# A change to a kernel

A Trainium2 kernel in raw Bass. Each change is traced through the code before it is run; then its result is given, and at the end why.

## The inputs

From the reference program:

~~~python
D_MODEL = 1024
BATCH = 1
SEQ = 2048
DEPTH = 1
POOL_WIDTH = D_MODEL // 4
POOL_GROUPS = 4
POOL_GDIM = POOL_WIDTH // POOL_GROUPS
POOL_WINDOWS = (2, 4, 8, 16)
HEAD_DIM = 128
ATTN_WIDTH = D_MODEL - POOL_WIDTH
N_HEADS = ATTN_WIDTH // HEAD_DIM
N_KV_HEADS = 2
KV_WIDTH = N_KV_HEADS * HEAD_DIM
IDX_HEADS = 8
IDX_DIM = 64
TOPK_MAX = 256
QBLK = 128
ROPE_THETA = 500000.0
ROPE_DIM = HEAD_DIM // 4
IDX_ROPE_DIM = IDX_DIM // 4
N_EXPERTS = 32
TOP_K = 4
D_FF = D_MODEL
SWIGLU_LIMIT = 7.0
SWIGLU_ALPHA = 1.702
ALPHA_RES = (2.0 * DEPTH) ** 0.25
BETA_INIT = (8.0 * DEPTH) ** -0.25
LN_EPS = 1e-5
NEG_INF = -1e30
OFF_POOL = 0
OFF_Q = OFF_POOL + POOL_WIDTH
OFF_K = OFF_Q + ATTN_WIDTH
OFF_V = OFF_K + KV_WIDTH
OFF_IQ = OFF_V + KV_WIDTH
OFF_IK = OFF_IQ + IDX_HEADS * IDX_DIM
OFF_IW = OFF_IK + IDX_DIM
IN_WIDTH = OFF_IW + IDX_HEADS
kernel_name = "hymba_pool_dsa_moe_deepnorm"
~~~

The reference program's inputs, by name, type and shape:

~~~text
x: float32 [1, 2048, 1024]
positions: int32 [1, 2048]
ln_in_g: float32 [1024]
ln_in_b: float32 [1024]
w_in: float32 [1, 1024, 2120]
w_pool: float32 [1, 4, 64, 64]
pool_scale: float32 [1, 256]
w_out: float32 [1, 1024, 1024]
ln1_g: float32 [1, 1024]
ln1_b: float32 [1, 1024]
w_router: float32 [1, 1024, 32]
b_router: float32 [1, 32]
w_gate_up: float32 [1, 32, 1024, 2048]
b_gate_up: float32 [1, 32, 2048]
w_down: float32 [1, 32, 1024, 1024]
b_down: float32 [1, 32, 1024]
ln2_g: float32 [1, 1024]
ln2_b: float32 [1, 1024]
~~~

## The kernel

This version passes the check below. Parts that the changes do not touch are left out, as marked.

~~~python
from contextlib import ExitStack
import numpy as np
import concourse.bass as bass
from concourse import mybir
F32 = mybir.dt.float32
F32R = mybir.dt.float32r
I32 = mybir.dt.int32
U32 = mybir.dt.uint32
BF16 = mybir.dt.bfloat16
ALU = mybir.AluOpType
ACT = mybir.ActivationFunctionType
AX = mybir.AxisListType.X
P = 128
SEQ = 2048
D = 1024
TILES = SEQ // P
KD = D // P
POOL_W, POOL_GROUPS = D // 4, 4
POOL_G = POOL_W // POOL_GROUPS
WINDOWS = (2, 4, 8, 16)
HEAD = 128
HEADS = (D - POOL_W) // HEAD
KV = 2
# ... lines 24 to 30 stand in the diff
EXPERTS, TOP_E, FF = 32, 4, D
LIMIT, SWI_ALPHA = 7.0, 1.702
ALPHA_RES = 2.0 ** 0.25
# ... lines 34 to 42 left out
BANK = 512
NQI = HEADS + IDX_H * IDX_D // P
ROT = (HEADS + KV) * HEAD
ROWS = 3 * P
GRAIN = 16
WIDTHS = tuple(range(ROWS, 2 * P - 17, -GRAIN))
REST = 64
VISITS = 64
SHORT = WIDTHS.index(2 * P + REST)
MAX_VISITS = EXPERTS + SEQ * TOP_E // ROWS
# ... lines 53 to 59 left out
def project_stage(nc, A, S, D_):
# ... lines 61 to 63 left out
    BITS, RELUS, ACCS = 32, 4, 3
    GAPS = 16
    CLEARS = 12
    SHARE = (MAX_VISITS - EXPERTS) * ROWS // CLEARS
# ... lines 68 to 74 stand in the diff
    chunk0 = [sum(chunks[:s]) for s in range(len(SCORED) + 1)]
    def schedule():
        score_at, bits_at, done_at = [], {t: [] for t in range(TILES + 1)}, []
        now, left = 0, SLICE
        for s, b in enumerate(SCORED):
# ... lines 80 to 86 left out
            bit, pick = s_keys[s] * 1.045 + 900, s_keys[s] * 6.8 + 1000
            done = 0
            while done <= BITS:
                cost = bit if done < BITS else pick
# ... lines 91 to 93 left out
                left -= cost
                if bits_at[now] and bits_at[now][-1][0] == s:
                    bits_at[now][-1][2] = done + 1
                else:
                    bits_at[now].append([s, done, done + 1])
# ... lines 99 to 105 stand in the diff
        todo = {gap: [] for gap in range(GAPS)}
        if t:
            for g in range(4):
                todo[3 + g].append(("turn_q", t - 1, g))
        if t + 1 < TILES:
            todo[8].append(("turn_h", t + 1, 0))
            todo[10].append(("turn_h", t + 1, 1))
        if t in score_at:
            s = score_at.index(t)
            gap = GAPS - 1 - 4 * chunks[s]
# ... lines 116 to 124 left out
    with ExitStack() as ctx:
        def sb(name, shape, dt=F32):
            return ctx.enter_context(nc.sbuf_tensor(name, shape, dt))
        def sem(name):
            return ctx.enter_context(nc.semaphore(name))
        w_in = sb("w_in_sb", [P, KD, IN_W])
        x_in = sb("x_in", [P, 2, D])
# ... lines 132 to 134 left out
        gain = sb("gain_in", [P, D])
        bias = sb("bias_in", [P, D])
# ... lines 137 to 145 left out
        prod = sb("rope_prod", [P, 4, (HEADS + KV) * NF + (IDX_H + 1) * NFI])
        zeros = sb("zeros", [P, P])
        iw_now = sb("iw_now", [P, 2, IDX_H])
        small = sb("small1", [P, 24])
        stats, mean_var = small[:, 0:12], small[:, 12:14]
# ... lines 151 to 158 stand in the diff
        iw_turned = sb("iw_turned_e", [P, CUTS, 2])
        w_sum = sb("w_sum_e", [P, CUTS, 2, CUT])
        acc = ctx.enter_context(nc.psum_tensor("proj_acc", [P, ACCS, BANK], F32))
        tr = ctx.enter_context(nc.psum_tensor("proj_tr", [P, 2, 4, P], F32))
        pair = ctx.enter_context(nc.psum_tensor("pair_e", [P, 2, BANK], F32))
        total = ctx.enter_context(nc.psum_tensor("total_e", [P, BANK], F32))
        s_const = sem("p_const")
        s_bits = sem("p_bits")
        s_win = [sem(f"p_win{n}") for n in range(5)]
        s_x = [sem("p_x0"), sem("p_x1")]
        s_var = sem("p_var")
# ... lines 170 to 175 stand in the diff
        s_tq = sem("p_tq")
        s_qi = sem("p_qi")
        s_pj = sem("p_pj")
        s_pjf = sem("p_pjf")
# ... lines 180 to 188 left out
        s_sc = sem("p_sc")
# ... lines 190 to 194 left out
        with nc.Block() as block:
            @block.sync
            def _(sp):
                def load_x(t):
# ... lines 199 to 202 left out
                    sp.dma_start(x_in[:, slot], D_["x"][t * P:(t + 1) * P, :]).then_inc(s_x[slot], 16)
                def load_queries(s):
# ... lines 205 to 211 left out
                    for c in range(IDX_H // 2):
                        sp.dma_start(iw_turned[c * CUT:(c + 1) * CUT],
                                     D_["iw"][b * P:(b + 1) * P, 2 * c:2 * c + 2].rearrange(
                                         "(g q) j -> q g j", q=CUT),
                                     allow_slow_non_contiguous=True).then_inc(s_iw, 16)
# ... lines 217 to 223 stand in the diff
                sp.dma_start(bias[:], A["ln_in_b"].partition_broadcast(P)).then_inc(s_const, 16)
                sp.dma_start(inv_f[:], A["inv_freq"].partition_broadcast(P)).then_inc(s_const, 16)
                sp.dma_start(pos_i[:], A["positions"].rearrange("b (t p) -> p (b t)", p=P),
                             allow_slow_non_contiguous=True).then_inc(s_const, 16)
                for n, (c0, width) in enumerate(CHUNKS):
# ... lines 229 to 238 left out
                stored = 0
                for t in range(TILES):
                    sp.wait_ge(s_h, t + 1)
                    sp.dma_start(D_["h"][t * P:(t + 1) * P, :], x_in[:, t % 2]).then_inc(s_hst[t % 2], 16)
# ... lines 243 to 253 left out
                for n in range(2):
                    sp.wait_ge(s_hst[n], 8 * TILES)
                    sp.wait_ge(s_mst[n], 16 * len(SEARCHED[n::2]))
                sp.wait_ge(s_early, 16 * TOPK // P + 1)
            @block.gpsimd
            def _(pool):
# ... lines 260 to 265 left out
                                            iw_turned[:].rearrange("p g j -> p (g j)").unsqueeze(2).broadcast_to(shape),
                                            ALU.mult).then_inc(s_wd, 1)
# ... lines 268 to 279 stand in the diff
                nc.gpsimd.memset(same_row[:], 0.0)
                for b in range(TOPK // P):
                    nc.gpsimd.memset(causal[b][:], 0.0)
                pool.drain()
                nc.gpsimd.affine_select(out=S["ident"][:], in_=S["ident"][:], compare_op=ALU.not_equal,
                                        fill=1.0, base=0, pattern=[[-1, P]], channel_multiplier=1
# ... lines 286 to 291 left out
                for b in range(TOPK // P):
                    op = nc.gpsimd.affine_select(out=causal[b][:], in_=causal[b][:], compare_op=ALU.is_ge, fill=NEG,
                                                 base=b * P, pattern=[[-1, (b + 1) * P]], channel_multiplier=1)
                op.then_inc(s_early, 1)
# ... lines 296 to 301 stand in the diff
            @block.vector
            def _(dve):
                def angles():
# ... lines 305 to 310 left out
                    for out, quarter in ((sin, 0.0), (cos, 0.25)):
# ... lines 312 to 318 left out
                        for part in (6.28125, float(np.float32(two_pi - 6.28125) // 2 ** -19 * 2 ** -19), None):
                            part = two_pi if part is None else part
# ... lines 321 to 329 left out
                def norm(t):
                    slot = t % 2
                    dve.wait_ge(s_x[slot], 16 * (t // 2 + 1))
                    nc.vector.bn_stats(stats[:, 0:6], x_in[:, slot, 0:512])
                    nc.vector.bn_stats(stats[:, 6:12], x_in[:, slot, 512:1024])
                    dve.drain()
                    nc.vector.bn_aggr(mean_var, stats)
# ... lines 337 to 344 stand in the diff
                    nc.vector.tensor_tensor(x_in[:, slot], x_in[:, slot], bias[:], ALU.add).then_inc(s_h, 1)
                def rotate(t):
# ... lines 347 to 349 left out
                    halves = []
# ... lines 351 to 370 left out
                def search(n, first, last):
                    if first == 0:
                        dve.wait_ge(s_causal, n + 1)
                        if n >= 2:
# ... lines 375 to 381 stand in the diff
                        nc.vector.scalar_tensor_tensor(turn, n_reach, float(TOPK), bit_value[:, i:i + 1],
                                                       ALU.is_lt, ALU.mult)
# ... lines 384 to 403 left out
                dve.wait_ge(s_const, 64)
# ... lines 405 to 421 left out
            def _(pe):
                def turn_h(t, g):
                    pe.wait_ge(s_h, t + 1)
# ... lines 425 to 436 left out
                def index(s, c, i):
                    u = IDX_H * (chunk0[s] + c) + i
                    at, width = c * BANK, min(BANK, s_keys[s] - c * BANK)
                    if c == 0 and i == 0:
                        pe.wait_ge(s_iq, 16 * (s + 1))
                        pe.wait_ge(s_qi, 4 * SCORED[s] + 4)
                    wait(pe, s_relu, u)
                    for g, j in UNITS[i:i + 2]:
                        rows = slice(IDX_D * j, IDX_D * (j + 1))
                        nc.tensor.matmul(pair[:, j, 0:width], iq[rows, g], S["ikT"][rows, at:at + width],
                                         start=True, stop=True).then_inc(s_idx, 1)
                def weigh_units(s, c, i):
# ... lines 449 to 452 left out
                    if i == 0:
                        wait(pe, s_sc, chunk0[s] + c)
# ... lines 455 to 459 left out
                do = {"turn_h": turn_h, "turn_q": turn_q, "pair": index, "weigh": weigh_units}
# ... lines 461 to 481 left out
            def _(act):
                def out_of_h(t, g):
# ... lines 484 to 486 left out
                    nc.scalar.activation(hT[:, t % 2, 4 * g:4 * g + 4], tr[:, 0], ACT.Copy).then_inc(s_hT, 1)
                def out_of_q(t, g):
# ... lines 489 to 492 left out
                    if g == 0:
                        nc.scalar.activation(stage[:, slot, 0:4], tr[:, 1], ACT.Copy).then_inc(s_qi, 1)
# ... lines 495 to 498 left out
                    elif g == 2:
                        nc.scalar.activation(
                            stage[:, slot, 6:10].rearrange("p a n -> p (a n)").rearrange(
                                "p (g c q) -> p c g q", g=CUTS, c=4),
                            tr[:, 1].rearrange("p c (g q) -> p c g q", g=CUTS), ACT.Copy).then_inc(s_qi, 1)
                    else:
                        nc.scalar.activation(S["ikT"][:, t * P:(t + 1) * P], tr[:, 1, 0], ACT.Copy).then_inc(s_qi, 1)
# ... lines 506 to 509 left out
                        nc.scalar.dma_start(D_["iw"][t * P:(t + 1) * P, :], iw_now[:, slot]).then_inc(s_iwst[slot], 16)
# ... lines 511 to 513 left out
                        row = EXPERTS * ROWS + t * SHARE
# ... lines 515 to 543 left out
                def out_of_score(s, c, i):
                    if i == 0:
                        return
                    at, width = c * BANK, min(BANK, s_keys[s] - c * BANK)
# ... lines 548 to 554 stand in the diff
                for j, out in enumerate((sin, cos)):
                    act.wait_ge(s_trig, 2)
                    nc.scalar.activation(out[:], out[:], ACT.Sin).then_inc(s_trig, 1)
# ... lines 558 to 569 left out
def attend_stage(nc, A, S, D_):
    SCALE = HEAD ** -0.5
# ... lines 572 to 574 left out
    BITS, SELECT = 32, 5
    PAIRS = IDX_H // 2
    STEPS = PAIRS + 1
    SPAN = BANK // 2
# ... lines 579 to 589 stand in the diff
    loaded = [b < EARLY for b in ORDER]
    n_loaded = [sum(loaded[:k]) for k in range(TILES + 1)]
    halves = [0] + [-(-n // SPAN) for n in s_keys[1:]]
# ... lines 593 to 647 stand in the diff
                do[name](k, *at)
        def gap(head, name, of, *at):
            head = head if head[0] < TILES else None
            if 0 <= of < TILES:
                piece(name, of, *at, head)
            elif head:
                piece("exp", *head)
        def scored(*key):
# ... lines 656 to 668 stand in the diff
            search(k, 0)
            piece("diag", k - 1, 1)
            gap((k, 0), "values", k - 1, 1, 0)
            piece("mix", k - 1, 1)
            scored("values", k - 1, 1, 0)
            piece("logits", k, 1)
# ... lines 675 to 690 left out
            scored("values", k, 0, False)
            piece("logits", k, 4)
            search(k, 4)
            gap((k, 4), "values", k, 0, 1)
            piece("mix", k, 0)
# ... lines 696 to 702 stand in the diff
            piece("tail", k, 1)
            piece("transpose", k - 1, 0)
            piece("tail", k, 2)
            piece("exp", k, 5)
            piece("pool", k)
            piece("tail", k, 3)
# ... lines 709 to 713 left out
    with ExitStack() as ctx:
        def sb(name, shape, dt=F32):
            return ctx.enter_context(nc.sbuf_tensor(name, shape, dt))
        def sem(name):
            return ctx.enter_context(nc.semaphore(name))
# ... lines 719 to 721 left out
        gain = sb("gain_1", [P, D])
        bias = sb("bias_1", [P, D])
        band = sb("band_sb", [P, 2, POOL_GROUPS, P])
        w_pool = sb("w_pool_sb", [P, 2, P])
        pool_scale = sb("pool_scale_sb", [P, 2])
        q = sb("q_blk", [P, 2, HEADS, P])
        iq = sb("iq_blk", [P, NQI - HEADS, P])
# ... lines 729 to 736 stand in the diff
        iw_turned = sb("iw_turned", [P, TILES, CUTS, 2])
        w_sum = sb("w_sum", [P, CUTS, 2, CUT])
        probs = sb("probs", [P, 4, SEQ])
        probsT = sb("probsT", [P, 2, REP, P])
# ... lines 741 to 751 left out
        before = sb("before", [P, P])
# ... lines 753 to 755 left out
        stats, mean_var = small[:, 26:38], small[:, 38:40]
        var_eps, minus_half, rstd, shift = (small[:, j:j + 1] for j in (40, 41, 42, 43))
# ... lines 758 to 769 left out
        chosen = sb("chosen", [P, EXPERTS])
        so_far = S["so_far"]
        def mask_of(k):
            if not loaded[k]:
                return mask[:, SEARCHED.index(ORDER[k]) % 2, 0:keys[k]]
            if keys[k] <= EARLY * P // 2:
                return mask_early[:, (k % 2) * (EARLY * P // 2):(k % 2) * (EARLY * P // 2) + keys[k]]
            return mask_early[:, 0:keys[k]]
        qk = ctx.enter_context(nc.psum_tensor("qk", [P, SEQ], F32))
        idx = ctx.enter_context(nc.psum_tensor("idx", [P, 4, SPAN], F32))
# ... lines 780 to 787 stand in the diff
        s_const = sem("a_const")
        s_weights = sem("a_weights")
# ... lines 790 to 799 left out
        s_sc = sem("a_sc")
# ... lines 801 to 807 left out
        s_pt = sem("a_pt")
        s_pts = sem("a_pts")
# ... lines 810 to 838 left out
        with nc.Block() as block:
            @block.sync
            def _(sp):
                def load_iq(s):
# ... lines 843 to 845 left out
                    else:
                        for n in range(2):
                            sp.wait_ge(S["qi_stored"][n], 8 * TILES)
                    sp.dma_start(iq[:], D_["qi"][b * P:(b + 1) * P, HEADS * P:].rearrange(
                        "p (c n) -> p c n", n=P)).then_inc(s_iq, 16)
                def load_q(k):
                    b = ORDER[k]
                    wait(sp, s_qk, HEADS * (k - 1))
                    sp.wait_ge(S["qi_stored"][b % 2], 8 * TILES if k > 1 else 16 * (b // 2 + 1))
# ... lines 855 to 863 stand in the diff
                                 ).then_inc(s_ml[n_loaded[k] % 2], 16)
                load_q(0)
                load_mask(0)
                load_iq(1)
                for n in range(2):
                    sp.wait_ge(S["iw_stored"][n], 8 * TILES)
# ... lines 870 to 875 left out
                sp.dma_start(band[:], A["band"][:, 1:3]).then_inc(s_const, 16)
                sp.dma_start(band0, A["band"][:, 0]).then_inc(s_const, 16)
                sp.dma_start(pool_scale[:], A["pool_scale"].rearrange("l (c p) -> p (l c)", p=P),
                             allow_slow_non_contiguous=True).then_inc(s_const, 16)
                sp.wait_ge(s_made, 2)
                for g in range(POOL_GROUPS):
                    at = (g % 2) * POOL_G
                    sp.dma_start(w_pool[at:at + POOL_G, g // 2, at:at + POOL_G], A["w_pool"][0, g]
                                 ).then_inc(s_const, 16)
# ... lines 885 to 888 left out
                sp.dma_start(D_["lists"][0:EXPERTS * SEQ, :].rearrange("(p n) o -> p (n o)", p=P),
                             res[:, 0:EXPERTS * SEQ // P].bitcast(I32)).then_inc(s_clear, 16)
                sp.dma_start(D_["lists"][EXPERTS * SEQ:, :].rearrange("(p n) o -> p (n o)", p=P),
                             res[:, 0:TAIL // P].bitcast(I32)).then_inc(s_clear, 16)
                for out, name in ((gain, "ln1_g"), (bias, "ln1_b")):
                    sp.dma_start(out[:], A[name][0].partition_broadcast(P)).then_inc(s_weights, 16)
                def fetch(k):
# ... lines 896 to 912 stand in the diff
                        load_iq(s + 1)
                def transpose(k, n):
                    if n:
                        return
                    b = ORDER[k]
                    sp.wait_ge(s_h1, k + 1)
                    sp.dma_start(D_["h1"][b * P:(b + 1) * P, :], h1[:]).then_inc(s_h1st, 16)
# ... lines 920 to 923 left out
            def _(pool):
# ... lines 925 to 948 left out
                def scored(s):
                    b = SEARCHED[s]
                    pool.wait_ge(s_sc, half0[s + 1])
                    tail = scores[s][:, b * P:(b + 1) * P]
# ... lines 953 to 970 left out
                def norm(k):
# ... lines 972 to 982 left out
                    nc.gpsimd.tensor_tensor(h1[:], h1[:], bias[:], ALU.add).then_inc(s_h1, 1)
# ... lines 984 to 1000 left out
            def _(dve):
                def search(s, first, last):
# ... lines 1003 to 1006 left out
                    row, reach = scores[s], mask[:, s % 2, 0:s_keys[s]]
# ... lines 1008 to 1016 left out
                def select(n):
                    s, m = scores[n], mask[:, n % 2, 0:s_keys[n]]
                    nc.vector.tensor_scalar(m, s, limit, 0.0, ALU.is_gt, ALU.add, accum_out=n_reach)
                    dve.drain()
                    nc.vector.scalar_tensor_tensor(s, s, limit, m, ALU.is_ge, ALU.add)
                    nc.vector.tensor_scalar(n_reach, n_reach, -float(TOPK), None, ALU.add)
                    dve.drain()
                    nc.vector.tensor_scalar(m, s, 1.0, None, ALU.is_equal)
                    dve.drain()
                    nc.vector.tensor_tensor(m[:, 0:1], m[:, 0:1], n_reach, ALU.add)
                    dve.drain()
                    nc.vector.tensor_tensor_scan(m, m, m, 0.0, ALU.add, ALU.add)
                    dve.drain()
                    nc.vector.scalar_tensor_tensor(s, m, 0.0, s, ALU.is_le, ALU.add)
                    dve.drain()
                    nc.vector.tensor_scalar(m, s, 2.0, NEG, ALU.is_lt, ALU.mult).then_inc(s_mask, 1)
                def logits(k, i):
# ... lines 1034 to 1098 left out
            def _(pe):
                last = {}
# ... lines 1101 to 1104 left out
                def index(s, p):
                    h, m = divmod(p, STEPS)
                    u = PAIRS * (half0[s] + h) + m
                    at, width = h * SPAN, min(SPAN, s_keys[s] - h * SPAN)
                    if p == 0:
                        pe.wait_ge(s_iq, 16 * s)
                    if m == 0:
                        wait(pe, s_sc, half0[s] + h)
                    wait(pe, s_relu, u)
                    for g, j in UNITS[2 * m:2 * m + 2]:
                        rows = slice(IDX_D * j, IDX_D * (j + 1))
                        nc.tensor.matmul(idx[:, 3 * j, 0:width], iq[rows, g], S["ikT"][rows, at:at + width],
                                         start=True, stop=True).then_inc(s_idx, 1)
# ... lines 1118 to 1127 left out
                def host(*slot):
# ... lines 1129 to 1133 left out
                def logits(k, i):
# ... lines 1135 to 1158 left out
                def values(k, g, part, head):
# ... lines 1160 to 1213 left out
                def half(k, n, head):
# ... lines 1215 to 1244 left out
                def tail(k, n):
# ... lines 1246 to 1265 left out
            def _(act):
# ... lines 1267 to 1274 left out
                def keep(s, h):
# ... lines 1276 to 1279 left out
                    nc.scalar.activation(scores[s][:, at:at + width], acc[:, 0:width], ACT.Copy).then_inc(s_sc, 1)
                def host(*slot):
                    for s, p in hosted.get(slot, ()):
                        if p % STEPS == PAIRS:
                            keep(s, p // STEPS)
                        else:
                            rectify(s, p)
# ... lines 1287 to 1293 stand in the diff
                    if n >= 4:
                        of = g // 2
                        act.wait_ge(s_pt, pv0[of] + (g % 2 + 1) * (ORDER[of] + 1))
                    if i == 0:
                        wait(act, s_inv, KV * k)
                    nc.scalar.activation(probs[:, n % 4, 0:keys[k]], qk_of(k, i), ACT.Exp,
                                         bias=n_max[:, i:i + 1], scale=SCALE, accum_out=sums[:, i:i + 1]
                                         ).then_inc(s_exp, 1)
                def values(k, g, part, head):
# ... lines 1303 to 1305 left out
                    some = values_part(k, g, part)
                    spot = min(some.start + 2, some.stop) if g or not part else some.stop
                    for c in some:
# ... lines 1309 to 1312 left out
                        nc.scalar.activation(probsT[:, (v0 + c) % 2].rearrange("p a b -> p (a b)"),
                                             turned[:, 0:REP * P], ACT.Copy).then_inc(s_pts, 1)
# ... lines 1315 to 1331 left out
                def pool(k):
                    if k == 0:
                        act.wait_ge(s_const, CONSTS)
# ... lines 1335 to 1340 left out
                def half(k, n, head):
# ... lines 1342 to 1353 left out
                def norm(k):
                    act.wait_ge(s_rstd, k + 1)
                    nc.scalar.activation(h1[:], res[:], ACT.Identity, bias=shift, scale=rstd).then_inc(s_norm, 1)
                def transpose(k, n):
                    act.wait_ge(s_ht, 2 * k + 2 - n)
                    wait(act, s_rl, k)
                    nc.scalar.activation(h1T[:, 4 * n:4 * n + 4].rearrange("p a b -> p (a b)"), (turned, o_acc)[n][:],
                                         ACT.Copy).then_inc(s_hts, 1)
                def tail(k, n):
# ... lines 1363 to 1378 left out
def place_stage(nc, A, S, D_):
    with ExitStack() as ctx:
        def sb(name, shape, dt=F32):
            return ctx.enter_context(nc.sbuf_tensor(name, shape, dt))
        b_rows = sb("b_rows", [EXPERTS, 2 * FF])
        counts = sb("counts", [P, EXPERTS])
        blocks = sb("blocks", [P, EXPERTS], I32)
# ... lines 1386 to 1395 left out
        upto = sb("upto", [P, len(WIDTHS), EXPERTS])
        ends = sb("ends_f", [P, len(WIDTHS)])
        class_no = sb("class_no", [P, len(WIDTHS)])
        first, visit_no, expert_no = S["first"], S["visit_no"], S["expert_no"]
        count = ctx.enter_context(nc.psum_tensor("count", [P, BANK], F32))
        row = ctx.enter_context(nc.psum_tensor("row", [P, 3, VISITS], F32))
# ... lines 1402 to 1408 left out
        with nc.Block() as block:
            @block.sync
            def _(sp):
# ... lines 1412 to 1415 left out
            def _(pool):
# ... lines 1417 to 1426 left out
            def _(pe):
# ... lines 1428 to 1439 left out
            def _(act):
# ... lines 1441 to 1443 left out
            def _(dve):
# ... lines 1445 to 1499 left out
def experts_stage(nc, A, S, D_):
    with ExitStack() as ctx:
        def sb(name, shape, dt=F32):
            return ctx.enter_context(nc.sbuf_tensor(name, shape, dt))
        def sem(name):
            return ctx.enter_context(nc.semaphore(name))
# ... lines 1506 to 1524 left out
        row = sig[:].rearrange("p a b -> p (a b)")[:, 0:TILES * EXPERTS].rearrange("p (t e) -> p t e", e=EXPERTS)
# ... lines 1526 to 1557 left out
        def first(v):
            return isinstance(v, int) and v == 0
        with nc.Block() as block:
            @block.sync
            def _(sp):
# ... lines 1563 to 1596 left out
            def _(pool):
# ... lines 1598 to 1624 left out
            def _(pe):
# ... lines 1626 to 1706 left out
                for n, width in enumerate(WIDTHS):
                    end = pe.value_load(S["ends"][0:1, n:n + 1], min_val=0, max_val=MAX_VISITS)
# ... lines 1709 to 1712 left out
            def _(dve):
# ... lines 1714 to 1766 left out
                nc.vector.tensor_scalar(S["first"][:], S["first"][:], float(ROWS), None, ALU.mult)
# ... lines 1768 to 1784 left out
            def _(act):
# ... lines 1786 to 1804 left out
                halves = D_["y"].rearrange("(b r) (h n) -> b r h n", r=REST, h=2)
# ... lines 1806 to 1865 left out
def combine_stage(nc, A, S, D_):
    with ExitStack() as ctx:
        def sb(name, shape, dt=F32):
            return ctx.enter_context(nc.sbuf_tensor(name, shape, dt))
        def sem(name):
            return ctx.enter_context(nc.semaphore(name))
        AHEAD, SUMS, OUTS = 4, 3, 3
        gain = sb("gain_2", [P, D])
        bias = sb("bias_2", [P, D])
# ... lines 1875 to 1881 left out
        total = sb("total", [P, OUTS, D])
# ... lines 1883 to 1886 left out
        s_const = sem("c_const")
# ... lines 1888 to 1900 left out
        with nc.Block() as block:
            @block.sync
            def _(sp):
# ... lines 1904 to 1921 left out
            def _(pool):
# ... lines 1923 to 1936 left out
                for t in range(TILES):
                    slot = t % OUTS
                    var_eps, rstd = small[:, slot, 14:15], small[:, slot, 15:16]
# ... lines 1940 to 1944 left out
            def _(pe):
# ... lines 1946 to 1972 left out
            def _(dve):
# ... lines 1974 to 1986 left out
                def sums(t):
                    slot, at = t % OUTS, t % AHEAD
                    stats, mean_var, var_eps = small[:, slot, 0:12], small[:, slot, 12:14], small[:, slot, 14:15]
# ... lines 1990 to 2017 left out
            def _(act):
# ... lines 2019 to 2022 left out
def build(nc, A, upto=9):
    with ExitStack() as ctx:
        def sb(name, shape, dt=F32):
            return ctx.enter_context(nc.sbuf_tensor(name, shape, dt))
        S = {"ident": sb("ident", [P, P]),
             "pick": sb("pick", [P, TILES, TOP_E, EXPERTS], BF16),
             "rank": sb("rank", [P, TILES, EXPERTS]),
             "gates": sb("gates", [P, TILES, TOP_E]),
             "so_far": sb("so_far", [P, EXPERTS]),
             "ones": sb("ones", [P, P]),
             "expert_no": sb("expert_no", [P, EXPERTS]),
             "visit_no": sb("visit_no", [P, 1])}
        D_ = {"x": A["x"].rearrange("b s d -> (b s) d"),
              "h": nc.dram_tensor("h_dram", (SEQ, D), F32).ap(),
              "iw": nc.dram_tensor("iw_dram", (SEQ, IDX_H), F32).ap(),
              "mask": nc.dram_tensor("mask_dram", (EARLY * P, EARLY * P), BF16).ap(),
              "h1": nc.dram_tensor("h1_dram", (SEQ, D), F32).ap(),
              "pos_list": nc.dram_tensor("pos_list_dram", (SEQ * TOP_E,), I32).ap(),
              "gate_list": nc.dram_tensor("gate_list_dram", (SEQ * TOP_E,), F32).ap(),
              "lists": nc.dram_tensor("lists_dram", (EXPERTS * SEQ + TAIL, 1), I32).ap(),
              "y": nc.dram_tensor("y_dram", (MAX_VISITS * ROWS, D), F32).ap(),
              "qi": nc.dram_tensor("qi_dram", (SEQ, NQI * P), F32).ap()}
        with ExitStack() as c2:
# ... lines 2046 to 2055 left out
            S["qi_stored"] = [c2.enter_context(nc.semaphore(f"qi_stored{n}")) for n in range(2)]
            S["iw_stored"] = [c2.enter_context(nc.semaphore(f"iw_stored{n}")) for n in range(2)]
# ... lines 2058 to 2062 left out
        S["first"] = sb("first", [P, EXPERTS])
# ... lines 2064 to 2100 left out
~~~

## The check

Each version is built for the chip and then run in the instruction-level simulator with its race detector on. The run must end, and the outputs must be finite and agree with the reference within bounds. A version can fail by a data race, a semaphore race, a deadlock, NaN or inf, wrong values, a read of memory that it has not written, or a refusal by the build. The simulator fills memory that was never written with NaN and refuses most reads of bytes that still belong to an earlier tile.

## Change 1, to the kernel above

~~~diff
--- before.py
+++ after.py
@@ -24,7 +24,7 @@
 REP = HEADS // KV
 IDX_H, IDX_D = 8, 64
 TOPK = min(256, SEQ // 4)
-EARLY = 7
+EARLY = 8
 THETA = 500000.0
 ROPE_D, IDX_ROPE_D = HEAD // 4, IDX_D // 4
 NF, NFI = ROPE_D // 2, IDX_ROPE_D // 2
@@ -68,7 +68,7 @@
     SHARE_N = next(n for n in range(1, SHARE + 1) if SHARE % n == 0 and SHARE // n <= P)
     assert SHARE * CLEARS == (MAX_VISITS - EXPERTS) * ROWS
     CHUNKS = [(n * BANK, min(BANK, IN_W - n * BANK)) for n in range(5)]
-    SEARCHED = tuple(range(TOPK // P, EARLY))
+    SEARCHED = tuple(range(TOPK // P, EARLY - 2)) + (EARLY - 1, EARLY - 2)
     SCORED = SEARCHED + (EARLY,)
     s_keys = [P * (b + 1) for b in SCORED]
     chunks = [-(-n // BANK) for n in s_keys]
@@ -99,7 +99,7 @@
                 done += 1
             done_at.append(now)
         return score_at, bits_at, done_at
-    SLICE = 25000
+    SLICE = 30000
     score_at, bits_at, done_at = schedule()
     assert max(score_at) < TILES
     def actions(t):
@@ -151,8 +151,14 @@
         var_eps, minus_half, rstd = small[:, 14:15], small[:, 15:16], small[:, 16:17]
         limit, n_reach, turn = small[:, 18:19], small[:, 19:20], small[:, 20:21].bitcast(I32)
         bit_value, bit_next, same_row = S["bit_value"], S["bit_next"], S["same_row"]
-        scores = S["scores"][:].rearrange("p (s n) -> p s n", s=2)
-        mask = sb("mask_e", [P, 2, EARLY * P], BF16)
+        masks = sb("mask_e", [P, (2 * EARLY - 1) * P], BF16)
+        assert all(n <= (EARLY - s % 2) * P for s, n in enumerate(s_keys[:-1])) and 2 * EARLY * P == SEQ
+        def scores_of(s):
+            at = s % 2 * (EARLY + 1) * P
+            return S["scores"][:, at:at + s_keys[s]]
+        def mask_of(s):
+            at = s % 2 * EARLY * P
+            return masks[:, at:at + s_keys[s]]
         causal = [sb(f"causal{b}_e", [P, (b + 1) * P], BF16) for b in range(TOPK // P)]
         relu = sb("relu_e", [P, RELUS, BANK])
         iq = sb("iq_e", [P, NQI - HEADS, P])
@@ -170,6 +176,7 @@
         s_rstd = sem("p_rstd")
         s_half = sem("p_half")
         s_h = sem("p_h")
+        s_scaled = sem("p_scaled")
         s_hst = [sem("p_hst0"), sem("p_hst1")]
         s_th = sem("p_th")
         s_hT = sem("p_hT")
@@ -217,7 +224,7 @@
                 def store_mask(s):
                     b = SEARCHED[s]
                     sp.wait_ge(s_mask, s + 1)
-                    sp.dma_start(D_["mask"][b * P:(b + 1) * P, 0:s_keys[s]], mask[:, s % 2, 0:s_keys[s]]
+                    sp.dma_start(D_["mask"][b * P:(b + 1) * P, 0:s_keys[s]], mask_of(s)
                                  ).then_inc(s_mst[s % 2], 16)
                 load_x(0)
                 sp.dma_start(gain[:], A["ln_in_g"].partition_broadcast(P)).then_inc(s_const, 16)
@@ -268,12 +275,20 @@
                 def cut(s):
                     b = SCORED[s]
                     pool.wait_ge(s_sc, chunk0[s + 1])
-                    tail = scores[:, s % 2, b * P:(b + 1) * P]
+                    tail = scores_of(s)[:, b * P:(b + 1) * P]
                     nc.gpsimd.affine_select(out=tail, in_=tail, compare_op=ALU.is_ge, fill=NEG, base=0,
                                             pattern=[[-1, P]], channel_multiplier=1).then_inc(s_causal, 1)
                 def power(t):
                     pool.wait_ge(s_var, t + 1)
                     nc.gpsimd.tensor_tensor(rstd, var_eps, minus_half, ALU.pow).then_inc(s_rstd, 1)
+                def affine(t):
+                    row = x_in[:, t % 2]
+                    if t == 1:
+                        pool.wait_ge(s_const, 64)
+                    pool.wait_ge(s_scaled, t)
+                    nc.gpsimd.tensor_tensor(row, row, gain[:], ALU.mult)
+                    pool.drain()
+                    nc.gpsimd.tensor_tensor(row, row, bias[:], ALU.add).then_inc(s_h, 1)
                 nc.gpsimd.memset(S["ident"][:], 0.0)
                 nc.gpsimd.memset(zeros[:], 0.0)
                 nc.gpsimd.memset(minus_half, -0.5)
@@ -296,6 +311,7 @@
                 for t in range(TILES):
                     if t + 1 < TILES:
                         power(t + 1)
+                        affine(t + 1)
                     if t in score_at:
                         prepare(score_at.index(t))
                         cut(score_at.index(t))
@@ -337,8 +353,11 @@
                     dve.drain()
                     nc.vector.tensor_scalar(var_eps, mean_var[:, 1:2], EPS, None, ALU.add).then_inc(s_var, 1)
                     dve.wait_ge(s_rstd, t + 1)
-                    nc.vector.tensor_scalar(x_in[:, slot], x_in[:, slot], mean_var[:, 0:1], rstd,
-                                            ALU.subtract, ALU.mult)
+                    op = nc.vector.tensor_scalar(x_in[:, slot], x_in[:, slot], mean_var[:, 0:1], rstd,
+                                                 ALU.subtract, ALU.mult)
+                    if t:
+                        op.then_inc(s_scaled, 1)
+                        return
                     dve.drain()
                     nc.vector.tensor_tensor(x_in[:, slot], x_in[:, slot], gain[:], ALU.mult)
                     dve.drain()
@@ -375,7 +394,7 @@
                             dve.wait_ge(s_mst[n % 2], 16 * (n // 2))
                         nc.vector.memset(limit, 0.0)
                         dve.drain()
-                    s, m = scores[:, n % 2, 0:s_keys[n]], mask[:, n % 2, 0:s_keys[n]]
+                    s, m = scores_of(n), mask_of(n)
                     for i in range(first, min(last, BITS)):
                         nc.vector.tensor_scalar(m, s, limit, 0.0, ALU.is_ge, ALU.add, accum_out=n_reach)
                         dve.drain()
@@ -548,7 +567,7 @@
                     act.wait_ge(s_wsum, IDX_H * (chunk0[s] + c + 1))
                     if c == 0 and s >= 2:
                         act.wait_ge(s_mask, s - 1)
-                    nc.scalar.activation(scores[:, s % 2, at:at + width], total[:, 0:width], ACT.Copy).then_inc(s_sc, 1)
+                    nc.scalar.activation(scores_of(s)[:, at:at + width], total[:, 0:width], ACT.Copy).then_inc(s_sc, 1)
                 do = {"turn_h": out_of_h, "turn_q": out_of_q, "pair": rectify, "weigh": out_of_score}
                 out_of_h(0, 0)
                 out_of_h(0, 1)
@@ -579,11 +598,9 @@
     CUT = 2 * P // IDX_H
     CUTS = P // CUT
     UNITS = ((0, 0), (1, 1), (2, 0), (3, 1), (1, 0), (0, 1), (3, 0), (2, 1))
-    PHASES = ((0, 1, 2), (3, 7), (4, 15), (5, 14), (6, 13), (12,), (11,), (10,), (9,), (8,))
-    SEARCHED = tuple(b for blocks in PHASES for b in blocks if b >= EARLY)
+    ORDER = (1, 0, 3, 8, 4, 14, 5, 13, 7, 12, 15, 6, 11, 10, 2, 9)
+    SEARCHED = tuple(b for b in ORDER if b >= EARLY)
     assert SEARCHED[0] == EARLY
-    ORDER = tuple(b for blocks in PHASES for b in blocks)
-    PHASE = tuple(p for p, blocks in enumerate(PHASES) for b in blocks)
     N_SEARCH = len(SEARCHED)
     keys = [P * (b + 1) for b in ORDER]
     s_keys = [P * (b + 1) for b in SEARCHED]
@@ -593,55 +610,88 @@
     half0 = [sum(halves[:s]) for s in range(N_SEARCH + 1)]
     pv0 = [sum(2 * (b + 1) for b in ORDER[:k]) for k in range(TILES + 1)]
     cut = [(b + 2) // 2 for b in ORDER]
-    def slots(k, tail):
-        out = []
-        if k:
-            out += [("values", k - 1, 1, c) for c in range(ORDER[k - 1] + 1)]
-            out += [("half", k - 1, n, c) for n in range(2) for c in range(4)]
-        out += [("values", k, 0, c) for c in range(ORDER[k] + 1)]
-        return out + [("tail", k, 0, c) for c in range(4) if tail]
-    hosted, last_of = {}, {}
-    for s in range(1, N_SEARCH):
-        steps = [k for k in range(TILES) if PHASE[k] == s - 1]
-        need = STEPS * halves[s]
-        free = [slot for k in steps for slot in slots(k, False)]
-        if len(free) < need:
-            free = [slot for k in steps for slot in slots(k, True)]
-        for p in range(need):
-            slot = free[p * len(free) // need]
-            hosted.setdefault(slot, []).append((s, p))
-        name, of, g, c = slot
-        last_of[name, of, g, c >= cut[of] if (name, g) == ("values", 0) else 0] = s
     def values_part(k, g, part):
         if g:
             return range(ORDER[k] + 1)
         return range(cut[k]) if part == 0 else range(cut[k], ORDER[k] + 1)
-    def bits():
-        def steps_in(name, of, g, some):
-            return 650 * sum(len(hosted.get((name, of, g, c), ())) for c in some)
-        upto = {}
-        for s in range(N_SEARCH):
-            gaps = [(k, i) for k in range(TILES) if PHASE[k] == s for i in range(HEADS)]
-            work = []
-            for k, i in gaps:
-                w = keys[k] * 2.2 + 400
-                b, b1 = ORDER[k], ORDER[k - 1] if k else -1
-                if i == 0:
-                    w += (b1 + 1) * 1000 + steps_in("values", k - 1, 1, range(b1 + 1))
-                elif i < 3 and k:
-                    w += 7700 + steps_in("half", k - 1, i - 1, range(4))
-                elif i == 3:
-                    w += cut[k] * 1000 + steps_in("values", k, 0, range(cut[k]))
-                elif i == 4:
-                    w += (b + 1 - cut[k]) * 1000 + 1000 + steps_in("values", k, 0, range(cut[k], b + 1))
-                elif i == 5:
-                    w += 5000 + steps_in("tail", k, 0, range(4))
-                work.append(w)
-            for n, slot in enumerate(gaps):
-                end = round(BITS * sum(work[:n + 1]) / sum(work[:-1])) if n < len(gaps) - 1 else BITS
-                upto[slot] = (s, end, n == len(gaps) - 1)
-        return upto
-    upto = bits()
+    def places(k, i):
+        if i == 0:
+            return [("values", k - 1, 1, c) for c in range(ORDER[k - 1] + 1)] if k else []
+        if i < 3:
+            return [("half", k - 1, i - 1, c) for c in range(4)] if k else []
+        if i < 5:
+            return [("values", k, 0, c) for c in values_part(k, 0, i - 3)]
+        return [("tail", k, 0, c) for c in range(4)] if k < 3 else []
+    def plan():
+        hosted, last_of, bits = {}, {}, {}
+        gaps = [(k, i) for k in range(TILES) for i in range(HEADS)]
+        scored, chosen, chosen_at, free = {0: -1}, {}, {}, {}
+        host, step, s, bit = 1, 0, 0, 0
+        tensor, vector = 20000.0, 0.0
+        def cost(s, n):
+            return s_keys[s] * 1.045 + 870 if n < BITS else s_keys[s] * 6.0 + 2500
+        def take(gap, s, first, last):
+            entries = bits.setdefault(gap, [])
+            if entries and entries[-1][0] == s:
+                entries[-1][2] = last
+            else:
+                entries.append([s, first, last])
+        for n, (k, i) in enumerate(gaps):
+            b = ORDER[k]
+            if i == 0 and b >= EARLY:
+                own = SEARCHED.index(b)
+                if s <= own:
+                    assert s == own and scored[s] < n - 1
+                    vector += sum(cost(s, x) for x in range(bit, BITS + 1))
+                    take(gaps[n - 1], s, bit, BITS + 1)
+                    chosen[s], chosen_at[s] = n - 1, vector
+                    s, bit = s + 1, 0
+                tensor = max(tensor, chosen_at[own])
+            logits = keys[k] * 2.2 + 300
+            done = tensor + logits
+            some = places(k, i)
+            fill = (300, 7700, 7700, 0, 800, 5000)[i] * (k > 0 or i > 2) + 1000 * len(some) * (i in (0, 3, 4))
+            if host < N_SEARCH and (host < 2 or chosen.get(host - 2, n) < n and chosen_at[host - 2] <= tensor + 2000):
+                for place in (slot for slot in some for _ in range(2 if k < 3 else 1)):
+                    if step < STEPS * halves[host]:
+                        hosted.setdefault(place, []).append((host, step))
+                        step += 1
+                        fill += 650
+                        if step == STEPS * halves[host]:
+                            name, of, g, c = place
+                            part = c >= cut[of] if (name, g) == ("values", 0) else 0
+                            last_of[name, of, g, part] = host
+                            scored[host] = n
+                if host in scored:
+                    host, step = host + 1, 0
+            vector = max(vector, done) + keys[k] * 1.06 + 350
+            exp = vector + keys[k] * 0.72 + 750
+            vector += (3000, 0, 0, 6000, 0, 300)[i]
+            tensor = done + fill
+            if not halved(k) and i == 4:
+                tensor = max(tensor, vector + keys[k] * 0.72 + 450)
+            elif not halved(k) or i == 4:
+                tensor = max(tensor, exp)
+            if i in (0, 3) and fill > 2000:
+                tensor = max(tensor, exp + fill - 3000)
+            if i == HEADS - 1:
+                free[b] = n
+            while s < N_SEARCH and scored.get(s, n) < n and (s < 2 or free.get(SEARCHED[s - 2], n) < n):
+                if not bit:
+                    vector = max(vector, done)
+                if vector + cost(s, bit) * 0.6 > tensor + logits:
+                    break
+                vector += cost(s, bit)
+                take((k, i), s, bit, bit + 1)
+                bit += 1
+                if bit > BITS:
+                    chosen[s], chosen_at[s] = n, vector
+                    s, bit = s + 1, 0
+        assert host == s == N_SEARCH
+        return hosted, last_of, bits
+    def halved(k):
+        return keys[k] <= SEQ // 2
+    hosted, last_of, bits = plan()
     def walk(do):
         def piece(name, k, *at):
             if 0 <= k < TILES and name in do:
@@ -656,13 +706,11 @@
             if key in last_of and "scored" in do:
                 do["scored"](last_of[key])
         def search(k, i):
-            if (k, i) in upto and "search" in do:
-                s, last, _ = upto[k, i]
-                before = [n for slot, (of, n, _) in upto.items() if of == s and slot < (k, i)]
-                do["search"](s, max(before, default=0), last)
-        def select(k):
-            if (k, HEADS - 1) in upto and upto[k, HEADS - 1][2] and "select" in do:
-                do["select"](upto[k, HEADS - 1][0])
+            if "search" in do:
+                for s, first, last in bits.get((k, i), ()):
+                    do["search"](s, first, min(last, BITS))
+                    if last > BITS:
+                        do["select"](s)
         for k in range(TILES + 2):
             piece("logits", k, 0)
             piece("choose", k - 2)
@@ -696,7 +744,6 @@
             scored("values", k, 0, True)
             piece("logits", k, 5)
             search(k, 5)
-            select(k)
             piece("differ", k)
             piece("tail", k, 0)
             piece("transpose", k - 1, 1)
@@ -729,8 +776,7 @@
         h = sb("h_blk", [P, D])
         scores_odd = sb("scores_odd", [P, SEQ])
         scores = [(scores_odd if s % 2 else S["scores"])[:, 0:s_keys[s]] for s in range(N_SEARCH)]
-        scores[0] = S["scores"][:, SEQ // 2 * (EARLY % 2):SEQ // 2 * (EARLY % 2) + s_keys[0]]
-        band0 = S["scores"][:, 0:POOL_GROUPS * P].rearrange("p (g n) -> p g n", n=P)
+        band0 = S["scores"][:, SEQ - POOL_GROUPS * P:].rearrange("p (g n) -> p g n", n=P)
         mask = sb("mask", [P, 2, SEQ], BF16)
         mask_early = sb("mask_early", [P, EARLY * P], BF16)
         relu = sb("relu", [P, PAIRS, 2, SPAN])
@@ -780,8 +826,6 @@
         acc = idx[:, 2]
         turned = ctx.enter_context(nc.psum_tensor("turned_a", [P, BANK], F32))
         o_acc = ctx.enter_context(nc.psum_tensor("o_acc", [P, BANK], F32))
-        def halved(k):
-            return keys[k] <= SEQ // 2
         def qk_of(k, i):
             at = (i % 2) * (SEQ // 2) if halved(k) else 0
             return qk[:, at:at + keys[k]]
@@ -855,9 +899,8 @@
                     sp.dma_start(q[:, k % 2], D_["qi"][b * P:(b + 1) * P, 0:HEADS * P].rearrange(
                         "p (c n) -> p c n", n=P)).then_inc(s_q[k % 2], 16)
                 def load_mask(k):
-                    users = [j for j in range(k) if loaded[j]]
-                    if users and keys[k] <= EARLY * P // 2:
-                        users = [j for j in users if j % 2 == k % 2]
+                    users = [j for j in range(k) if loaded[j] and (
+                        max(keys[j], keys[k]) > EARLY * P // 2 or j % 2 == k % 2)]
                     if users:
                         sp.wait_ge(s_qk, HEADS * (users[-1] + 1))
                     sp.dma_start(mask_of(k), D_["mask"][ORDER[k] * P:(ORDER[k] + 1) * P, 0:keys[k]]
@@ -896,17 +939,19 @@
                     b = ORDER[k]
                     wait(sp, s_rl, k)
                     sp.dma_start(h[:], D_["h"][b * P:(b + 1) * P, :]).then_inc(s_hl, 16)
+                def apart(k):
+                    return not loaded[k] or max(keys[k], keys[k + 1]) <= EARLY * P // 2
                 def logits(k, i):
                     if i == 0:
                         if k >= 1 and k + 1 < TILES:
                             load_q(k + 1)
-                            if loaded[k + 1] and (not loaded[k] or keys[k + 1] <= EARLY * P // 2):
+                            if loaded[k + 1] and apart(k):
                                 load_mask(k + 1)
                 def route(k):
                     if k + 1 < TILES:
                         fetch(k + 1)
                 def late(k):
-                    if k + 1 < TILES and loaded[k + 1] and loaded[k] and keys[k + 1] > EARLY * P // 2:
+                    if 0 < k and k + 1 < TILES and loaded[k + 1] and not apart(k):
                         load_mask(k + 1)
                 def scored(s):
                     if s + 1 < N_SEARCH:
@@ -1287,7 +1332,7 @@
                 def exp(k, i):
                     n = HEADS * k + i
                     if n == 0:
-                        for stored in S["qi_stored"]:
+                        for stored in (*S["qi_stored"], *S["iw_stored"]):
                             act.wait_ge(stored, 8 * TILES)
                     act.wait_ge(s_max, n + 1)
                     g, j = divmod(n - 4, REP)
~~~

### Trace

1. Hunks in the diff's order.
 - `EARLY` 7 to 8. Project `SEARCHED` is (2,3,4,5,7,6) and `SCORED` adds 8. `SLICE` is 30000.
 - Project `scores_of(s)` and `mask_of(s)` replace half/half slots. `masks` is [P,1920] bf16.
 - New `s_scaled`. `store_mask`, `cut`, project `search` and `out_of_score` use the new views.
 - Pool `affine(t)` takes gain and bias for t>=1. DVE `norm` returns early for t>=1.
 - Attend gets a flat `ORDER`, a new `plan()` (`hosted`, `last_of`, `bits`), and a new `search` walk without `select(k)`.
 - `scores[0]` starts at column 0, and `band0` moves to columns 1536..2047 of `S["scores"]`.
 - `halved` moves up; `load_mask`, `apart` and `late` change.
 - The first `exp` also waits on `S["iw_stored"]`.

2. Project slots. `s_keys` = 384,512,640,768,1024,896,1152. The assert needs n <= 1024 for even s and n <= 896 for odd s. Its pairs (384,512), (640,768), (1024,896) all hold, and 2*8*128 = 2048. Odd scores occupy 1152..2047 at most, and even ones 0..1023. The last, s=6, occupies 0..1151 and touches no odd byte. The odd mask ends at 1024+896 = 1920, exactly the width. Reuse: `act.wait_ge(s_mask, s - 1)` at s=6 waits for 5, so s=4 has been selected. At s=5 it waits for 4, so s=3 has. Mask reuse waits `16 * (n // 2)` on `s_mst[n % 2]`, and each final count is 3 stores, matching `len(SEARCHED[n::2])`. Slots close.

3. Does block 7 before block 6 break scoring? PE waits `4 * SCORED[s] + 4`: 32 for s=4, then 28, already met. By the printed costs, s=0..2 take about 45k+50k+55k, five slices. Block 7 cannot reuse its even slot before that, about t=9, when tiles 0..7 are written. The whole search is about 314k+35k = 349k, or 11.6 slices of 30000. From t=3 or 4 it ends by about 16, and `bits_at` has keys through 16. The exact start rule is left out; nothing printed contradicts it.

4. Does `affine` race with DVE? For t=1, DVE's `tensor_scalar` increments `s_scaled` to 1, and Pool waits `s_scaled` >= 1 before multiplying `x_in[:, 1]`. Pool drains between mult and add, both in place on the same partitions. `s_h` follows the add. Gain and bias are covered by `pool.wait_ge(s_const, 64)`: exactly four loads of 16 increment it. At t=15 it waits 15, the last of 15 increments. All operands are fp32 SBUF, so Pool may touch them.

5. Is `s_h` a semaphore race with two writers? DVE makes the first increment in norm(0). Pool makes the second only after `s_scaled` = 1, which DVE issues after norm(1)'s drains. The order is fixed. `rstd` is rewritten by `power(t + 1)` only after `s_var` >= t+2, which follows DVE drains after the previous read. The removed drains stood directly before instructions now skipped. `mean_var` is rewritten after the next norm's drain.

6. Can Pool block? Iteration t does `power(t+1)` then `affine(t+1)`. The second waits for a DVE instruction directly behind `dve.wait_ge(s_rstd, ...)`, which `power` has just satisfied. No later Pool work is needed for it. No cycle arises.

7. Attend `ORDER` = 1,0,3,8,4,14,5,13,7,12,15,6,11,10,2,9 names each of 16 blocks once. `SEARCHED` = 8,14,13,12,15,11,10,9. `scores[0]` is columns 0..1151, where project s=6 wrote it.

8. Is `band0` overwritten before block 0 uses it? Block 0 is k=1. Columns from 1536 belong to `scores[2]` (1792 keys). Host 1 needs 5*8 = 40 steps. k=0 gives 4+8 = 12. k=1 gives 4+16+2 = 22, then 6 of the tail, so it ends at (1,5). Host 2 starts at (2,0) or later, after `piece("pool", 1)` in the walk, and reaches its column-1536 half last. On load, `band0` covers bytes of project s=5, whose mask store SP has already waited for. Clean.

9. Will `plan()` trip its asserts? Block 14 is at k=5 and host 1 is scored at (1,5). Host 2 (35 steps) is free to start once s=0 is chosen, by (2,5) at latest. k=3 offers 4+8+9 = 21 and k=4 9+8+5 = 22, so it is done by (4,2), before k=7. Host 3 (35) starts by k=5: 28, then 29 slots, done in k=6, needed for k=9. Host 4 (40): k=7 gives 28 and k=8 30, needed for k=10. Host 5 (30): k=9 gives 29, then k=10, needed for k=12. Host 6 (30): k=10 and k=11, needed for k=13. Host 7 (25): k=12 offers 27, needed for k=15. The time test is relieved by `tensor = max(tensor, chosen_at[own])`. The asserts hold.

10. Buffer reuse in attend. A search of s starts only after `free` of `SEARCHED[s-2]`. The forced path omits that test, but the block of s-1 lies between, so s-2's logits are long issued. Hosting of s needs `chosen.get(host - 2, n) < n`. Forced bits go in `gaps[n-1]`, before `logits(k, 0)`. A range with first 32 and last 33 gives an empty search and then `select`. `do["select"]` is unguarded; DVE, whose `search` is printed, also has `select`.

11. `load_mask`: loaded k = 0,1,2,4,6,8,11,14. k=2 (512 keys) takes half 0; `apart(1)` is true, and it waits `s_qk` 6 for k=0. k=4 (640) waits 18, k=6 waits 30, k=8 42, k=11 54, k=14 72. Each covers the last overlapping user. `late` never fires. The k=1 load stands in a part left out: neither old nor new `logits` or `late` issues it for these key counts. Mask rows 0..7 of DRAM have width 1024, enough.

12. Memory left by project. `iw_now` is read by in-flight stores on `S["iw_stored"]`, for which the printed end-of-block waits do not wait. `mask_early` grew 256 bytes and pushed `probs` up. The first `exp` now waits 128 on both semaphores (8 stores of 16 each). Hosted `relu` and `scores_odd` writes come at (0,3) or later on ACT, behind it. `iw_turned` loads come behind SP's own waits. `load_q(0)` now takes block 1 with `S["qi_stored"][1]` >= 16, the right parity and count.

13. Does any elided piece equate k=0 with block 0? The PE `differ` body and its choice of `band0` are left out; the printed ACT branch at k==0 only waits for constants. For k=1, b=0 the second values part is range(1,1), a case the former k=0 also had. Nothing printed goes wrong.

14. Weighing: no printed line gives a fault. The riskiest new access is Pool's in-place gain and bias on `x_in`, closed by `pool.wait_ge(s_scaled, t)` with `s_h` on its last instruction. Next is `probs` over `iw_now`, closed by the added wait. What risk remains lies in elided uses of k=0 and unseen layout. The forecast is a pass.

Verdict before the run: it passes the check (chance of passing: 77 in 100).

### Result

The version passed the check. It also gave the right result on a Trainium2 chip.

## Why change 1 passed

A near version failed with a data race:

~~~text
RaceCondition: Single-core race (core 0)
WRITE(probsT) without proper synchronization with prior op READ(iw_now) that updates iw_stored1 to 128, but this WRITE only waited on iw_stored1 >= 112. The prior op is SDMA packets on HWDGE queue of Activation (qActDynamicHW) engines 0,1,2,3,4,5,6,7,8,9,10,11,12,13,14,15 (#43 on engine 0).
Prior Instruction I-4573 : ACT DMACopy wait:S[p_pjf]>=80 out=[dt.float32@iw_dram_set+15360:[[8, 128], [1, 8]]] in=[dt.float32@iw_now_set+8:[[16, 128], [1, 8]]] queue=qActDynamicHW mode=Copy oob_is_err=True cce_op=AluOpType.bypass single_packet=False ant_dge_precooked=True  update:S[iw_stored1]+=16
[cut]
~~~

From that version to this one:

~~~diff
--- before.py
+++ after.py
@@ -653,5 +653,5 @@
             fill = (300, 7700, 7700, 0, 800, 5000)[i] * (k > 0 or i > 2) + 1000 * len(some) * (i in (0, 3, 4))
             if host < N_SEARCH and (host < 2 or chosen.get(host - 2, n) < n and chosen_at[host - 2] <= tensor + 2000):
-                for place in some * (2 if k < 3 else 1):
+                for place in (slot for slot in some for _ in range(2 if k < 3 else 1)):
                     if step < STEPS * halves[host]:
                         hosted.setdefault(place, []).append((host, step))
@@ -1333,5 +1333,5 @@
                     n = HEADS * k + i
                     if n == 0:
-                        for stored in S["qi_stored"]:
+                        for stored in (*S["qi_stored"], *S["iw_stored"]):
                             act.wait_ge(stored, 8 * TILES)
                     act.wait_ge(s_max, n + 1)
~~~

The easiest place to break was the memory that the attend stage takes over from the project stage. `nc.scalar.dma_start(D_["iw"][t * P:(t + 1) * P, :], iw_now[:, slot])` reads `iw_now` in the background, and the printed waits that end the project block cover `s_hst`, `s_mst` and `s_early`, not this store.

The near version's first `exp` waited only on `S["qi_stored"]`. Its message pairs a write of `probsT` with the DMA read of `iw_now` for `iw_dram` offset 15360 = 15 · 128 · 8, block 15, the last store in slot 1. The write was covered only up to `iw_stored1 >= 112`, seven stores, while that read brings it to 128. The source of the 112 is not printed.

This version loops over `(*S["qi_stored"], *S["iw_stored"])` and waits for `8 * TILES` = 128 on each: eight stores of 16. ACT meets it at `n == 0`, ahead of its `probsT` copies in `values`.

The rule is from the Trainium skill's DMA page: only the full completion count says that a DMA is done. That ACT queued the store itself orders nothing, and SP's own waits on `S["iw_stored"]` do not hold ACT. The message confirms the missing count. The chip run gave the right result for this version; the near version on a chip is not run.

The trace in hindsight. Step 12 decided it: it found that the printed end-of-block waits leave out `S["iw_stored"]`, and that the first `exp` now waits for 128 on both semaphores.

Step 14 is false in "`probs` over `iw_now`": the message names `probsT`. The closing wait is the same, because both are written by ACT behind it.

The other numbers recount correctly, among them 349k or 11.6 slices, 12 + 22 + 6 = 40 hosted steps, and mask waits of 6, 18, 30, 42, 54 and 72.

Step 3 rested partly on the left-out start rule of `schedule()`, step 11 on the unprinted load for k=1, and step 13 on the left-out PE `differ` body. The pass settles these for this version.

To carry over. When a change alters tile sizes or declaration order in a stage that reuses an earlier stage's SBUF, check that each engine writing there first waits, itself or through a barrier or a signal behind another engine's wait, for the full completion count of every DMA still reading the old bytes, including DMAs that this engine issued itself.
